# A change to a kernel

A Trainium2 kernel in raw Bass. Each change is traced through the code before it is run; then its result is given, and at the end why.

## The inputs

From the reference program:

~~~python
D_MODEL = 1024
BATCH = 1
SEQ = 256
DEPTH = 2
GRID_W = 64
CTX_LEN = 256
A_WIDTH = D_MODEL // 4
A_GROUPS = 4
A_GDIM = A_WIDTH // A_GROUPS
CHUNK = 128
B_HEAD_DIM = 64
B_HEADS = (D_MODEL // 2) // B_HEAD_DIM
B_KV_HEADS = B_HEADS // 4
B_WIDTH = B_HEADS * B_HEAD_DIM
WINDOW = 128
BLOCK = 128
C_V_DIM = 64
C_QK_DIM = C_V_DIM // 2
C_HEADS = (D_MODEL // 4) // C_V_DIM
C_WIDTH = C_HEADS * C_V_DIM
Q_BLOCK = 128
MIX_WIDTH = A_WIDTH + B_WIDTH + C_WIDTH
PROJ_SIZES = (2 * A_WIDTH, B_WIDTH, B_KV_HEADS * B_HEAD_DIM, B_KV_HEADS * B_HEAD_DIM,
              C_HEADS * 2 * C_QK_DIM, C_HEADS * 2 * C_QK_DIM, C_WIDTH)
PROJ_WIDTH = sum(PROJ_SIZES)
D_FF = 256 * ((8 * D_MODEL // 3 + 255) // 256)
CONV_W = 3
ROPE_BASE = 10000.0
EPS = 1e-6
N_MIXERS = 2
N_HEADS = 8
KV_HEADS = 2
GROUP = N_HEADS // KV_HEADS
HEAD_DIM = D_MODEL // N_HEADS
Q_DIM = N_HEADS * HEAD_DIM
KV_DIM = KV_HEADS * HEAD_DIM
AXIS_DIM = HEAD_DIM // 2
AXIS_PAIRS = AXIS_DIM // 2
D_FF_2 = 2816
def setup_inputs(seed=0):
    out = dict(first_inputs(seed))
    for name, value in second_inputs(seed + 1).items():
        if name != "x":
            out[name + "_2"] = value
    return out
def setup_inputs(seed=0):
    import zlib
    import numpy as np
    out = dict(_drawn_inputs(seed))
    spreads = {}
    factors = {'b_ada': 3.798,
     'norm1_g': 8.0,
     'norm2_g': 8.0,
     'a_bs': 8.0,
     'b_qnorm': 8.0,
     'b_knorm': 8.0,
     'b_sink': 8.0,
     'c_qnorm': 8.0,
     'c_knorm': 8.0,
     'c_lam': 8.0,
     'c_subln': 56.928,
     'conv_b': 8.0,
     'g_pre_mix_2': 3.428,
     'g_post_mix_2': 21.528,
     'g_post_ffn_2': 23.712,
     'g_q_2': 21.843,
     'g_k_2': 23.475,
     'b_pool_2': 64.0,
     'pool_scale_2': 29.264,
     'conv_b_2': 28.447,
     'b_mod_2': 3.312,
     'g_pre_ffn_2': 7.162}
    for name, (base, spread) in spreads.items():
        noise = np.random.default_rng([zlib.crc32(name.encode()), seed]).standard_normal(out[name].shape)
        drawn = base * np.exp(spread * noise) if base else spread * noise
        out[name] = __import__('jax').numpy.asarray(drawn.astype(out[name].dtype))
    for name, factor in factors.items():
        out[name] = (out[name] * factor).astype(out[name].dtype)
    return out
~~~

## The kernel

This version passes the check below. Parts that the changes do not touch are left out, as marked.

~~~python
import math
from contextlib import ExitStack
import numpy as np
import concourse.bass as bass
from concourse import mybir
F32, F32R, BF16 = mybir.dt.float32, mybir.dt.float32r, mybir.dt.bfloat16
ALU = mybir.AluOpType
ACT = mybir.ActivationFunctionType
AX = mybir.AxisListType
P = 128
D = 1024
KT = D // P
# ... lines 13 to 16 left out
NLAYER = 4
IS_L = [True, True, False, False]
TN = [512, 512, 512, 256]
TT = [512, 256, 256, 256]
# ... lines 21 to 28 left out
BASE = [sum(LAYER_BLOCKS[:l]) for l in range(NLAYER + 1)]
# ... lines 30 to 32 left out
TPROJ = [17, 16, 12, 8]
LAYER_TILES = [TPROJ[l] + NOUT[l] + NUP + KT for l in range(NLAYER)]
TBASE = [sum(LAYER_TILES[:l]) for l in range(NLAYER + 1)]
# ... lines 36 to 40 left out
L_QK = ["bk", "ck0", "ck1", "bq0", "bq1", "bq2", "bq3", "cq0", "cq1"]
S_PROJ = ["k0", "k1"] + [f"q{h}" for h in range(8)] + ["v0", "v1"]
S_QK = ["k0", "k1"] + [f"q{h}" for h in range(8)]
# ... lines 44 to 79 left out
def total(per, l):
    return sum(per[:l])
def qk_kind(l, name):
    if IS_L[l]:
        kind = name[0]
        isk = name[1] == "k"
        return kind, (2 if kind == "b" else 4), (4 if isk else TT[l] // P), name[:2]
    return "s", 1, (4 if name[0] == "k" else 2), ("gk" if name[0] == "k" else "gq")
def stat_cols(l):
# ... lines 89 to 91 left out
    for n in names:
        kind, nh, nt, _ = qk_kind(l, n)
# ... lines 94 to 98 left out
def build(nc, A):
    ctx = ExitStack()
    with ctx:
# ... lines 102 to 113 left out
        X = sb("X", [P, KT, 512])
# ... lines 115 to 160 left out
        QK = sb("QK", [P, 10, 512], at=w0)
# ... lines 162 to 172 left out
        SM = sb("SM", [P, 576], at=w0 + 87808)
        AVS = sb("AVS", [P, 4, 256], at=w0 + 65536)
        RE = sb("RE", [P, 2, 512], at=w0 + 38912 + 4096)
        SQK = sb("SQK", [P, 10, 512], at=w0)
# ... lines 177 to 183 left out
        banks = [ctx.enter_context(nc.psum_tensor(f"B{i}", [P, 512], F32)) for i in range(8)]
        GB, MODP, STAT, RB = banks[4], banks[5], banks[6], banks[7]
# ... lines 186 to 188 left out
        tab_in = [sem(f"tab_in{l}") for l in range(NLAYER)]
        raw_ready = [sem(f"raw_ready{s}") for s in range(4)]
        hi_done, lo_done, blk_used, drained = sem("hi_done"), sem("lo_done"), sem("blk_used"), sem("drained")
# ... lines 192 to 205 left out
        qsq, qstat, qrs, qrr, qre, qrb, qnorm, qrot, qrope, chain = (
            sem("qsq"), sem("qstat"), sem("qrs"), sem("qrr"), sem("qre"), sem("qrb"), sem("qnorm"), sem("qrot"),
            sem("qrope"), sem("chain"))
# ... lines 209 to 218 left out
        def vec(l, name, k=0, n=1):
            c = VCOL[l, name] + k
            return VEC[:, c:c + n]
# ... lines 222 to 255 left out
        qk_names = [L_QK, L_QK, S_QK]
# ... lines 257 to 288 left out
        SCALE = {"b": 64 ** -0.5, "c": 32 ** -0.5, "s": 128 ** -0.5}
        SBANK = [banks[0], banks[1], banks[4]]
        OBANK = [banks[6], banks[7]]
# ... lines 292 to 296 left out
        def proj_tiles(l):
            names, out, b = proj_names[l], [], 0
            while b < len(names):
                name = names[b]
                if not token_major(l, name):
                    out.append(dict(b=b, name=name, blocks=1, qs=None, last=True))
                    b += 1
                    continue
                blocks = 3 if name == "bv" else 2
                nq = proj_tokens(l, name) // P
                per = 512 // (P * blocks)
                for q in range(0, nq, per):
                    out.append(dict(b=b, name=name, blocks=blocks, qs=list(range(q, q + per)), last=q + per == nq))
                b += blocks
            assert len(out) == TPROJ[l]
            return out
        TILES = [proj_tiles(l) for l in range(3)]
        NSLOT = [max(TPROJ[l], len(qk_names[l]) + 5) for l in range(3)]
        PART0 = [sum(not T["last"] for m in range(l) for T in TILES[m]) for l in range(3)]
        def lagged(l, slot):
            nqk = len(qk_names[l])
            return [q if 0 <= q < nqk else None for q in (slot - 1, slot - 3, slot - 4)]
        def util_steps(l):
            n, steps = NITEM[l], {}
            groups = mix_groups(l)
            if IS_L[l]:
                nq, nc_ = TT[l] // P, 4 * (TT[l] // P)
                steps.setdefault(nc_ + 6, []).append(("a", 0))
                steps.setdefault(nc_ + 8, []).append(("a", 1))
                for j in range(nq):
                    steps.setdefault(nc_ + 10 + 2 * j, []).append(("m", j))
                for j in range(nq):
                    steps.setdefault(max(nc_ + 8 * j + 13, nc_ + 10 + 2 * (nq + j)), []).append(("m", nq + j))
            else:
                for j in range(len(groups)):
                    steps.setdefault(4 * j + 8, []).append(("m", j))
            return steps
        STEPS = [util_steps(l) for l in range(3)]
        norm_count = [8 * sum(w[0] == "n" for _, w in ROUNDS[:r]) for r in range(len(ROUNDS))]
# ... lines 336 to 353 left out
        def _(sp):
            sp.dma_start(CST[:], A["cst"]).then_inc(cst_in, 16)
            sp.dma_start(VEC[:], A["vec"]).then_inc(vec_in, 16)
            sp.dma_start(MOD[:].rearrange("p a b -> p (a b)"), A["bmod"]).then_inc(vec_in, 16)
            sp.dma_start(CV[:, 0:4 * KT], A["cvec"]).then_inc(cst_in, 16)
            sp.dma_start(X[:, :, 0:256], A["x"].rearrange("p (k t) -> p k t", k=KT)).then_inc(x_in, 16)
            sp.dma_start(X[:, :, 256:512], A["ctx"].rearrange("p (k t) -> p k t", k=KT)).then_inc(x_in, 16)
# ... lines 361 to 391 left out
            for kt in range(KT):
                sp.wait_ge(resid, 8 * 3 + kt + 1)
                sp.dma_start(A["out"][:, 256 * kt:256 * kt + 256], X[:, kt, 0:256]).then_inc(stored, 16)
            sp.wait_ge(stored, 16 * KT)
        @block.gpsimd
        def _(gp):
            gp.dma_start(LP[:].rearrange("p a b c -> p (a b c)"), A["lam"]).then_inc(lam_in, 16)
            def unit(g, kt):
                u, row = unit_index(g, kt), (8 * (g - 1) + kt) * P
                if unit_before(u) is not None:
                    gp.wait_ge(gw_used, unit_before(u) + 1)
                gp.dma_start(GW[HOME[u]][:].rearrange("p a b -> p (a b)"), A["wmod1"][row:row + P, :]
                             ).then_inc(gw_ready[HOME[u]], 16)
            def fetch(g, n, to, ready):
                row = (8 * (g - 1) + n // 2) * P
                gp.dma_start(to.rearrange("p a b -> p (a b)"),
                             A["wmod1"][row:row + P, 1024 * (n % 2):1024 * (n % 2) + 1024]).then_inc(ready, 16)
            def weigh(g):
# ... lines 410 to 414 left out
                for n in range(16):
                    win = WIN[g][n % 2][:]
                    gp.wait_ge(win_ready[n % 2], 16 * (8 * w + n // 2 + 1))
                    for v, r in enumerate(WEIGHED[g]):
# ... lines 419 to 421 left out
                        if n < 2:
                            gp.tensor_scalar(acc, win, c, None, ALU.mult).then_inc(weighed, 1)
                            continue
                        if k:
                            gp.wait_ge(weighed, k)
                        gp.tensor_scalar(WTMP[g], win, c, None, ALU.mult).then_inc(w_mul, 1)
                        gp.wait_ge(w_mul, k + 1 - 2 * nv - 4 * w)
                        gp.tensor_tensor(acc, acc, WTMP[g], ALU.add).then_inc(weighed, 1)
                    gp.wait_ge(weighed, done + nv * (n + 1))
                    if n + 2 < 16:
                        fetch(g, n + 2, win, win_ready[n % 2])
            def tables(l):
                if l:
                    gp.wait_ge(blk_used, BASE[l])
                if IS_L[l]:
                    gp.dma_start(TAB[:], A["tab_l"]).then_inc(tab_in[l], 16)
                    gp.dma_start(WST[:].rearrange("p a b -> p (a b)"), A["ws"][P * l:P * l + P, :]).then_inc(
                        tab_in[l], 16)
                    gp.dma_start(BS[:].rearrange("p a b -> p (a b)"), A["bs"][P * l:P * l + P, :]).then_inc(
                        tab_in[l], 16)
                elif l == 2:
                    gp.dma_start(TAB[:, 0:640], A["tab_s"]).then_inc(tab_in[l], 16)
                else:
                    gp.dma_start(CNT[:].rearrange("p a b -> p (a b)"), A["cnt"]).then_inc(tab_in[l], 16)
            def spread(l, q):
                col, _, _ = scols[l]
                _, nh, nt, _ = qk_kind(l, qk_names[l][q])
                c = 120 + col[qk_names[l][q]]
                k = total([9, 9, 10], l) + q
                gp.wait_ge(qrr, k + 1)
                if q >= 2:
                    gp.wait_ge(qrb, k - 1)
                gp.tensor_copy(RE[:, q % 2, 0:nt * P].rearrange("p (a b) -> p a b", b=P // nh),
                               SM[:, c:c + nt * nh].unsqueeze(2).broadcast_to((P, nt * nh, P // nh))
                               ).then_inc(qre, 1)
            def pads(l, q):
                gp.wait_ge(qrope, total([9, 9, 10], l) + q + 1)
                for j in range(2 if q == 0 else 4):
                    m = cst("half", j) if q == 0 else cst("strip", j)
                    k = j if q == 0 else 2 + 4 * (q - 1) + j
                    gp.tensor_scalar(KP[:, k, :], QK[:, q, :], m, None, ALU.mult).then_inc(keys_ready, 1)
            def proj(l):
                for i in range(NSLOT[l]):
                    if l == 2 and i == 3:
                        unit(7, 7)
                    if l == 0 and i < 14:
                        unit(1 + (i + 2) // 8, (i + 2) % 8)
                    root, _, rot = lagged(l, i)
                    if root is not None:
                        spread(l, root)
                    if rot is not None and rot < 3 and IS_L[l]:
                        pads(l, rot)
            gp.wait_ge(cst_in, 32)
            gp.wait_ge(mw_ready[3], 16)
            tables(0)
            unit(1, 0)
            unit(1, 1)
            proj(0)
            unit(3, 0)
            for kt in range(1, 8):
                gp.wait_ge(blk_used, OUT0[0] + kt)
                unit(3, kt)
            gp.wait_ge(blk_used, DOWN0[0])
            for n in range(32):
                if n >= 6:
                    gp.wait_ge(weighed_v, n - 5)
# ... lines 488 to 490 left out
            gp.wait_ge(blk_used, OUT0[1])
            gp.wait_ge(weighed_v, 32)
            weigh(6)
            gp.dma_start(X[:, :, 256:512], A["ctx2"].rearrange("p (k t) -> p k t", k=KT)).then_inc(ctx2_in, 16)
            gp.wait_ge(blk_used, DOWN0[1])
            gp.wait_ge(wsum_mm, 3)
            for kt in range(7):
                gp.wait_ge(blk_used, DOWN0[1] + 4 * kt)
# ... lines 499 to 503 left out
            for kt in range(3, 8):
                gp.wait_ge(blk_used, OUT0[2] + min(2 * kt - 5, 8))
                unit(8, kt)
            gp.wait_ge(gw_used, unit_index(8, 7) + 1)
            weigh(9)
            gp.wait_ge(blk_used, DOWN0[2])
            gp.wait_ge(wsum_mm, 4)
            for kt in range(8):
                gp.wait_ge(blk_used, DOWN0[2] + min(4 * kt, 24))
# ... lines 513 to 518 left out
        def _(act):
            act_f = nc.scalar.activation
            def hi_split(n4, s, kts):
# ... lines 522 to 524 left out
                act_f(WH[s][:, 0:kts, :], RAW[s][:, 0:kts, :], ACT.Copy).then_inc(hi_done, 1)
# ... lines 526 to 528 left out
            def row_out(g):
# ... lines 530 to 537 left out
                act_f(ROW[:], GB[:], ACT.Copy).then_inc(gb_ev, 1)
            def first_squares(kt):
# ... lines 540 to 543 left out
                act_f(SQ[:, kt % 2, :] if kt else ACC[:], X[:, kt, :], ACT.Square).then_inc(acc_sq, 1)
            def late_squares(key, c):
                l, which = key
                r = ROUND[key]
                if which[0] == "p":
                    act.wait_ge(drained, TBASE[l] + 2 * c + 2)
# ... lines 550 to 554 left out
                act_f(SQ[:, c % 2, :].rearrange("p (a b) -> p a b", b=256), src, ACT.Square).then_inc(sq_ready, 2)
            def roots(key):
                l, which = key
                r = ROUND[key]
                nt = (TN[l] if which == "n1" else TT[l]) // P
# ... lines 560 to 562 left out
                act_f(RS[:, 0:nt], STAT[:, 0:nt], ACT.Sqrt, scale=1.0 / D, bias=epsc).then_inc(rs_ready, 1)
            def norm_hi(key):
# ... lines 565 to 572 left out
                for kt in range(KT):
                    act.wait_ge(nt_ready, base + kt + 1)
                    for s in range(segs[t]):
                        if key == (3, "n1"):
                            act_f(PW[0][:, kt, 8:264], NORM[t][:, kt % 4, :], ACT.Identity, bias=mod(l, part, kt, 0))
                        out = HG[:, kt, :] if key == (3, "n1") else HH[:, kt, 256 * s:256 * s + 256]
                        ins = act_f(out, NORM[t][:, kt % 4, 256 * s:256 * s + 256],
# ... lines 580 to 593 left out
            def warm(func):
                act_f(WARM[:, warmed[0]:warmed[0] + 1], epsc, func)
                warmed[0] += 1
            def tile_squares(l, which, m, a, bank):
# ... lines 598 to 604 left out
                if not IS_L[l]:
                    act_f(out, bank[:, 0:t], ACT.Square).then_inc(acc_sq, 1)
                    return
                act.wait_ge(drained, (TOUT0[l] if which == "out" else TDOWN0[l]) + m + 1)
                if isinstance(m, int):
                    act_f(out, X[:, m, 0:t], ACT.Square).then_inc(acc_sq, 1)
                else:
                    act_f(SQ[:, a:a + 1, 0:t], X[:, bass.ds(m, 1), 0:t], ACT.Square).then_inc(acc_sq, 1)
            warmed = [0]
            def proj(l):
                col, _, _ = scols[l]
                nq = total([9, 9, 10], l)
                part = PART0[l]
                for i in range(NSLOT[l]):
                    if i < TPROJ[l]:
                        T = TILES[l][i]
                        name, n, bank = T["name"], BASE[l] + T["b"], banks[i % 3]
                        t = proj_tokens(l, name)
                        if T["last"]:
                            act.wait_ge(blk_used, n + T["blocks"])
                        else:
                            part += 1
                            act.wait_ge(tile_mm, part)
                        if name in qk_names[l]:
                            out = QK[:, i, 0:t] if IS_L[l] else SQK[:, i, 0:t]
                            if nq + i >= 2:
                                act.wait_ge(qstat, nq + i - 1)
                            act_f(SQ[:, i % 2, 0:t], bank[:, 0:t], ACT.Square).then_inc(qsq, 1)
                            act_f(out, bank[:, 0:t], ACT.Copy).then_inc(drained, 1)
                        elif name[:2] == "au":
                            act_f(AU[:, int(name[2]), 0:t], bank[:, 0:t], ACT.Gelu_apprx_tanh).then_inc(drained, 1)
                        else:
                            to = {"bv": VV, "av0": AV, "v0": SV}[name]
                            nqs, w = len(T["qs"]), P * T["blocks"]
                            act_f(to[:, T["qs"][0]:T["qs"][0] + nqs, :],
                                  bank[:, 0:nqs * w].rearrange("p (a b) -> p a b", b=w),
                                  ACT.Gelu_apprx_tanh if name == "av0" else ACT.Copy).then_inc(drained, 1)
                    root, _, _ = lagged(l, i)
                    if root is not None:
                        name = qk_names[l][root]
                        kind, nh, nt, _ = qk_kind(l, name)
                        c, w = col[name], nh * nt
                        act.wait_ge(qstat, nq + root + 1)
                        act_f(SM[:, c:c + w], STAT[:, c:c + w], ACT.Sqrt, scale=1.0 / {"b": 64, "c": 32, "s": P}[kind],
                              bias=epsc).then_inc(qrs, 1)
                    if i < TPROJ[l] and TILES[l][i]["last"]:
                        for b in range(TILES[l][i]["blocks"]):
                            ahead(BASE[l] + TILES[l][i]["b"] + b)
                    if (l, i) in ((0, 7), (0, 15), (1, 5), (2, 8)):
                        row_out({(0, 7): 1, (0, 15): 2, (1, 5): 5, (2, 8): 7}[l, i])
                    if IS_L[l] and i == 5:
                        act.wait_ge(tab_in[l], 48)
                        for k in range(3):
                            src = ident if k == 0 else TAB[:, LT[f"mask{k - 1}"]:LT[f"mask{k - 1}"] + P]
                            ins = act_f(BFC[:, k, :], src, ACT.Copy)
                        ins.then_inc(bfc, 1)
            def attention(l):
                its = ITEMS[l]
                ub, ib, gbs = total(NUNIT, l), total(NITEM, l), total(NGROUP, l)
                def exps(it):
                    for m in range(len(it["maps"])):
                        u = it["u"] + m
                        nk = it["keys"][1] - it["keys"][0]
# ... lines 668 to 671 left out
                        act_f(PB[:, u % 4, 0:nk], SBANK[u % 3][:, 0:nk], ACT.Exp, bias=SM[:, 320 + u:321 + u],
                              scale=SCALE[it["kind"]], accum_out=SM[:, 384 + u:385 + u]).then_inc(p_done, 1)
                    if it["kind"] == "b" and it["last"]:
                        g = it["qt"]
                        act.wait_ge(sink_in, g + 1 + (4 if l else 0))
                        act_f(SM[:, 8 * g:8 * g + 8], SM[:, 8 * g:8 * g + 8], ACT.Exp).then_inc(sink_exp, 1)
                def copy_pt(it):
                    i = it["n"]
                    nk = it["keys"][1] - it["keys"][0]
# ... lines 681 to 683 left out
                    act_f(PTS[:, i % 2, 0:nk], banks[2 + i % 2][:, 0:nk], ACT.Copy).then_inc(pt_ev, 1)
                def mean_roots():
                    nq = TT[l] // P
                    act.wait_ge(c_sq, total([4, 2], l) + nq)
                    act.wait_ge(av_sq, 2 * l + 2)
                    act_f(SM[:, 104:104 + TT[l] // 32], SM[:, 240:240 + TT[l] // 32], ACT.Sqrt, scale=1.0 / 64,
                          bias=epsc)
                    act_f(SM[:, 544:544 + 4 * nq], SM[:, 528:528 + 4 * nq], ACT.Sqrt, scale=1.0 / 64,
                          bias=epsc).then_inc(c_rs, 1)
                def gated_hi(b):
                    act.wait_ge(amul, 2 * l + b + 1)
                    act_f(HH[:, b, 0:TT[l]], AU[:, b, 0:TT[l]], ACT.Copy).then_inc(a_hi, 1)
                def mix_hi(j):
# ... lines 697 to 700 left out
                    if IS_L[l] and c == 512:
                        ins = act_f(out, src, ACT.Copy, scale=LAM[:, l, 3:4])
                    else:
                        ins = act_f(out, src, ACT.Copy)
# ... lines 705 to 718 left out
            def w_out(l):
                for m in range(NOUT[l]):
                    n = OUT0[l] + m
                    bank = banks[m % 4]
                    if m == 6:
                        warm(ACT.Sqrt)
                    if not IS_L[l]:
                        act.wait_ge(blk_used, n + 1)
                        tile_squares(l, "out", m, m % 2, bank)
                        act_f(YB[:, m, :], bank[:, 0:256], ACT.Copy, scale=DER[:, 2, m, 0:1]).then_inc(drained, 1)
# ... lines 729 to 732 left out
            def w_up(l):
                t = TT[l]
                def body(i, last):
                    for j in range(2):
# ... lines 737 to 746 left out
                        act_f(yg, banks[s0][:, 0:t], ACT.Identity, scale=g_w(1), bias=cbg).then_inc(affine, 1)
                        split(n4, s0, last)
                        act.wait_ge(drained, TUP0[l] + 4 * i + s0 + 1)
                        act_f(yg, yg, ACT.Silu).then_inc(silu_done, 1)
                        act.wait_ge(blk_used, 4 * n4 + s0 + 2)
                        if IS_L[l]:
# ... lines 753 to 756 left out
                            act_f(yv, banks[s0 + 1][:, 0:t], ACT.Identity, scale=v_w, bias=cbv).then_inc(affine, 1)
# ... lines 758 to 760 left out
                        else:
                            act.wait_ge(drained, TUP0[l] + 4 * i + s0 + 2)
                        mid = MIDH[t][:, pair, :] if isinstance(i, int) else MIDH[t][:, bass.ds(pair, 1), :]
                        act_f(mid, yv if isinstance(i, int) else Y[:, 2 * j + 1:2 * j + 2, 0:t], ACT.Copy).then_inc(
# ... lines 765 to 769 left out
            def w_down(l):
                def body(i, last):
                    if last:
                        warm(ACT.Sqrt)
                    for a in range(2):
                        for s in range(4):
                            n4 = DOWN0[l] // 4 + 2 * i + a
                            act.wait_ge(blk_used, 4 * n4 + s + 1)
                            if s == 3 and not IS_L[l]:
# ... lines 779 to 785 left out
                                act_f(yb, src, ACT.Copy, scale=gate).then_inc(drained, 1)
# ... lines 787 to 798 left out
            act_f(CV[:, 0:4 * KT], CV[:, 0:4 * KT], ACT.Silu).then_inc(cv_ready, 1)
            for l in range(2):
                act.wait_ge(lam_dots, l + 1)
                act_f(LAM[:, l, 0:2], LAM[:, l, 0:2], ACT.Exp).then_inc(lam_exp, 1)
# ... lines 803 to 807 left out
            for l in range(NLAYER):
# ... lines 809 to 816 left out
                else:
                    act.wait_ge(gw_used, unit_index(10, 3) + 1)
                    for g in range(4):
                        act.wait_ge(pooled, g + 1)
                        act_f(HH[:, 2 * g:2 * g + 2, 0:256], HG[:, 2 * g:2 * g + 2, :], ACT.Copy).then_inc(pool_hi, 1)
# ... lines 822 to 833 left out
        def _(dve):
            v = nc.vector
            links = [0]
            def link(ins):
                ins.then_inc(chain, 1)
                links[0] += 1
                dve.wait_ge(chain, links[0])
# ... lines 841 to 865 left out
            def roots(r, nt):
                dve.wait_ge(rs_ready, r + 1)
                v.reciprocal(RR[:, 0:nt], RS[:, 0:nt]).then_inc(rr_ready, 1)
                dve.wait_ge(rb_ready, r + 1)
            def norm(key):
# ... lines 871 to 879 left out
                if which[0] == "p":
                    base = 8 * POST[key]
                    def post(c):
# ... lines 883 to 885 left out
                        if key == (3, "p1"):
                            for e in range(2):
                                ins = v.scalar_tensor_tensor(out=out[:, e, :], in0=YB[:, 2 * c + e, :],
                                                             scalar=DER[:, 2, 2 * c + e, 0:1], in1=RB[:, 0:256],
                                                             op0=ALU.mult, op1=ALU.mult)
                        else:
                            ins = v.tensor_tensor(out, YB[:, 2 * c:2 * c + 2, :],
                                                  RB[:, 0:256].unsqueeze(1).broadcast_to((P, 2, 256)), ALU.mult)
                        ins.then_inc(post_t, 1)
                    def add_back(c):
                        dve.wait_ge(post_t, base // 2 + c + 1)
                        x = X[:, 2 * c:2 * c + 2, 0:256]
# ... lines 898 to 906 left out
                slot, part = (0, 0) if which == "n1" else (1, 3)
# ... lines 908 to 920 left out
                for kt in range(KT):
                    if kt >= 4:
                        dve.wait_ge(nh_ready if key == (3, "n1") else nl_ready, base + kt - 3)
                    for s in range(segs[t]):
                        cols = slice(256 * s, 256 * s + 256)
                        ins = v.scalar_tensor_tensor(out=NORM[t][:, kt % 4, cols], in0=X[:, kt, cols],
                                                     scalar=DER[:, slot, kt, s:s + 1], in1=RB[:, cols],
                                                     op0=ALU.mult, op1=ALU.mult)
# ... lines 929 to 935 left out
            def proj(l):
                names = qk_names[l]
                nq = total([9, 9, 10], l)
                col, _, _ = scols[l]
                store = QK if IS_L[l] else SQK
                def rope(q):
                    kind = qk_kind(l, names[q])[0]
                    tab, cc, ss = {"b": (LT, "c64", "s64"), "c": (LT, "c32", "s32"), "s": (ST, "c128", "s128")}[kind]
                    dve.wait_ge(qrot, nq + q + 1)
                    v.tensor_tensor(NT[:, q % 2, 0:256], banks[3][:, 0:256], TAB[:, tab[ss]:tab[ss] + 256], ALU.mult)
                    link(v.tensor_tensor(store[:, q, 0:256], store[:, q, 0:256], TAB[:, tab[cc]:tab[cc] + 256],
                                         ALU.mult))
                    v.tensor_tensor(store[:, q, 0:256], store[:, q, 0:256], NT[:, q % 2, 0:256],
                                    ALU.add).then_inc(qrope, 1)
                for i in range(NSLOT[l]):
                    root, norm_q, rot = lagged(l, i)
                    if norm_q is not None:
                        _, _, nt, gain = qk_kind(l, names[norm_q])
                        dve.wait_ge(qrb, nq + norm_q + 1)
                        v.scalar_tensor_tensor(out=store[:, norm_q, 0:nt * P], in0=store[:, norm_q, 0:nt * P],
                                               scalar=vec(l, gain), in1=RB[:, 0:nt * P], op0=ALU.mult,
                                               op1=ALU.mult).then_inc(qnorm, 1)
                    if rot is not None:
                        if rot == 0:
                            dve.wait_ge(tab_in[l], 48 if IS_L[l] else 16)
                        rope(rot)
                    if root is not None:
                        _, nh, nt, _ = qk_kind(l, names[root])
                        c = col[names[root]]
                        dve.wait_ge(qrs, nq + root + 1)
                        v.reciprocal(SM[:, 120 + c:120 + c + nh * nt], SM[:, c:c + nh * nt]).then_inc(qrr, 1)
                    if i < TPROJ[l] and TILES[l][i]["last"]:
                        for b in range(TILES[l][i]["blocks"]):
                            ahead(BASE[l] + TILES[l][i]["b"] + b)
                    if (l, i) in ((0, 10), (1, 4), (1, 9), (2, 11)):
                        mod_apply({(0, 10): 1, (1, 4): 4, (1, 9): 5, (2, 11): 7}[l, i], l // 2)
            def attention(l):
                its = ITEMS[l]
                ub, ib, gbs = total(NUNIT, l), total(NITEM, l), total(NGROUP, l)
                def maxima(it):
                    for m in range(len(it["maps"])):
                        u = it["u"] + m
                        nk = it["keys"][1] - it["keys"][0]
                        scale = SCALE[it["kind"]]
                        dve.wait_ge(sc_mm, ub + u + 1)
                        link(v.tensor_reduce(SM[:, 256 + u:257 + u], SBANK[u % 3][:, 0:nk], AX.X, ALU.max))
                        if it["kind"] == "b":
                            v.tensor_scalar(SM[:, 320 + u:321 + u], SM[:, 256 + u:257 + u],
                                            SK[:, l, it["col"]:it["col"] + 1], -scale, ALU.max,
                                            ALU.mult).then_inc(nm_done, 1)
                        else:
                            v.tensor_scalar(SM[:, 320 + u:321 + u], SM[:, 256 + u:257 + u], -scale, None,
                                            ALU.mult).then_inc(nm_done, 1)
                    if it["kind"] == "b" and it["last"]:
                        g, u0 = it["qt"], it["u"] - 7
                        dve.wait_ge(nm_done, ub + it["u"] + 1)
                        v.tensor_tensor(SM[:, 8 * g:8 * g + 8], SM[:, 320 + u0:328 + u0], vec(l, "sink", 0, 8),
                                        ALU.add).then_inc(sink_in, 1)
                def combine(it):
                    u = it["u"]
                    nk = it["keys"][1] - it["keys"][0]
                    dve.wait_ge(p_done, ub + u + 2)
                    link(v.reciprocal(SM[:, 464 + u:466 + u], SM[:, 384 + u:386 + u]))
                    link(v.scalar_tensor_tensor(out=SM[:, 465 + u:466 + u], in0=SM[:, 384 + u:385 + u],
                                                scalar=SM[:, 465 + u:466 + u], in1=LAM[:, l, 2:3], op0=ALU.mult,
                                                op1=ALU.mult))
                    v.scalar_tensor_tensor(out=PB[:, u % 4, 0:nk], in0=PB[:, (u + 1) % 4, 0:nk],
                                           scalar=SM[:, 465 + u:466 + u], in1=PB[:, u % 4, 0:nk], op0=ALU.mult,
                                           op1=ALU.add).then_inc(pd_done, 1)
                def group(it):
                    g, qt, kind = it["grp"], it["qt"], it["kind"]
                    bank = OBANK[g % 2]
                    dve.wait_ge(pv_mm, ib + it["n"] + 1)
                    if kind == "b":
                        k, u0 = qt, it["u"] - 7
                        dve.wait_ge(sink_exp, k + 1 + (4 if l else 0))
                        link(v.tensor_tensor(SM[:, 32 + 8 * k:40 + 8 * k], SM[:, 8 * k:8 * k + 8],
                                             SM[:, 384 + u0:392 + u0], ALU.add))
                        link(v.reciprocal(SM[:, 64 + 8 * k:72 + 8 * k], SM[:, 32 + 8 * k:40 + 8 * k]))
                        v.tensor_tensor(OT[:, qt, 0:512].rearrange("p (h c) -> p h c", c=64),
                                        bank[:, 0:512].rearrange("p (h c) -> p h c", c=64),
                                        SM[:, 64 + 8 * k:72 + 8 * k].unsqueeze(2).broadcast_to((P, 8, 64)),
                                        ALU.mult).then_inc(group_out, 1)
                    elif kind == "c":
                        u0 = it["u"] - 6
                        v.tensor_tensor(OT[:, qt, 512:768].rearrange("p (h c) -> p h c", c=64),
                                        bank[:, 0:256].rearrange("p (h c) -> p h c", c=64),
                                        SM[:, 464 + u0:472 + u0:2].unsqueeze(2).broadcast_to((P, 4, 64)),
                                        ALU.mult).then_inc(group_out, 1)
                        dve.wait_ge(group_out, gbs + g + 1)
                        if qt:
                            dve.wait_ge(c_sq, total([4, 2], l) + qt)
                        link(v.tensor_tensor(NT[:, 0, 0:256], OT[:, qt, 512:768], OT[:, qt, 512:768], ALU.mult))
                        v.tensor_reduce(SM[:, 528 + 4 * qt:532 + 4 * qt],
                                        NT[:, 0, 0:256].rearrange("p (h c) -> p h c", c=64), AX.X,
                                        ALU.add).then_inc(c_sq, 1)
                    else:
                        u0 = it["u"] - 3
                        link(v.reciprocal(SM[:, 464 + u0:468 + u0], SM[:, 384 + u0:388 + u0]))
                        c = 512 * (g % 2)
                        v.tensor_tensor(SOT[:, qt, c:c + 512].rearrange("p (h c) -> p h c", c=P),
                                        bank[:, 0:512].rearrange("p (h c) -> p h c", c=P),
                                        SM[:, 464 + u0:468 + u0].unsqueeze(2).broadcast_to((P, 4, P)),
                                        ALU.mult).then_inc(group_out, 1)
                def v_squares():
                    nq = TT[l] // P
                    dve.wait_ge(drained, TBASE[l] + TPROJ[l])
                    v.tensor_tensor(AVS[:, 0:nq, :], AV[:, 0:nq, :], AV[:, 0:nq, :], ALU.mult).then_inc(av_sq, 1)
# ... lines 1044 to 1048 left out
                def means():
                    nq = TT[l] // P
# ... lines 1051 to 1054 left out
                    v.tensor_tensor(o, o, SM[:, 224:224 + 4 * nq].unsqueeze(2).broadcast_to((P, 4 * nq, 64)),
                                    ALU.mult).then_inc(vn_ready, 1)
                    for qt in range(nq):
                        o = OT[:, qt, 512:768].rearrange("p (h c) -> p h c", c=64)
                        v.tensor_tensor(o, o, SM[:, 560 + 4 * qt:564 + 4 * qt].unsqueeze(2).broadcast_to((P, 4, 64)),
                                        ALU.mult).then_inc(ot_ready, 1)
                def gated(b):
                    t = TT[l]
                    dve.wait_ge(amix, 2 * l + b + 1)
                    dve.wait_ge(c_sq, total([4, 2], l) + t // P)
# ... lines 1065 to 1067 left out
                    v.tensor_tensor(AU[:, b, 0:t], AU[:, b, 0:t], NT[:, b, 0:t], ALU.mult).then_inc(amul, 1)
# ... lines 1069 to 1104 left out
            def residual(l, part, m, bank):
# ... lines 1106 to 1114 left out
                ins.then_inc(drained, 1)
# ... lines 1116 to 1132 left out
            def w_up(l):
# ... lines 1134 to 1137 left out
                def body(i, last):
                    for j in range(2):
# ... lines 1140 to 1147 left out
                        def taps(which):
# ... lines 1149 to 1151 left out
                            v.scalar_tensor_tensor(out=y[:, :, 1:256], in0=b[:, :, 0:255], scalar=w(0, which),
                                                   in1=y[:, :, 1:256], op0=ALU.mult, op1=ALU.add).then_inc(tap0, 1)
                            dve.wait_ge(tap0, affine_base(l) + per * pair + which + 1)
                            v.scalar_tensor_tensor(out=y[:, :, 0:255], in0=b[:, :, 1:256], scalar=w(2, which),
                                                   in1=y[:, :, 0:255], op0=ALU.mult, op1=ALU.add).then_inc(drained, 1)
# ... lines 1157 to 1159 left out
                        if IS_L[l]:
                            taps(1)
                            dve.wait_ge(silu_done, pg + 1)
                            dve.wait_ge(drained, TUP0[l] + 4 * i + s0 + 2)
                            v.tensor_tensor(yv, yv, yg, ALU.mult).then_inc(prod, 1)
                        else:
                            dve.wait_ge(silu_done, pg + 1)
                            dve.wait_ge(blk_used, 4 * n4 + s0 + 2)
                            v.tensor_tensor(yv, banks[s0 + 1][:, 0:t], yg, ALU.mult).then_inc(drained, 1)
# ... lines 1169 to 1178 left out
            def weigh(n):
# ... lines 1180 to 1183 left out
                if n % 16 < 2:
                    v.tensor_scalar(acc, WINV[n % 6][:], c, None, ALU.mult).then_inc(weighed_v, 1)
# ... lines 1186 to 1216 left out
            def pool(l):
# ... lines 1218 to 1225 left out
                dve.wait_ge(tab_in[3], 16)
# ... lines 1227 to 1243 left out
                for o in range(KT):
                    dve.wait_ge(blk_used, BASE[3] + o // 2 + 1)
                    v.tensor_scalar(YB[:, o, :], banks[o % 4][:, 0:256], vec(3, "bpool", o), vec(3, "pscale", o),
                                    ALU.add, ALU.mult).then_inc(drained, 1)
# ... lines 1248 to 1256 left out
            for l in range(2):
                v.tensor_reduce(LAM[:, l, 0:2], LPM[:, l], AX.X, ALU.add).then_inc(lam_dots, 1)
            for l in range(2):
# ... lines 1260 to 1263 left out
                v.tensor_scalar(LAM[:, l, 3:4], vec(l, "subln"), 1.0 - LAM_INIT[l], None, ALU.mult).then_inc(
# ... lines 1265 to 1293 left out
        def _(pe):
# ... lines 1295 to 1362 left out
            def norm_sums(key):
                l, which = key
                r = ROUND[key]
                nt = (TN[l] if which == "n1" else TT[l]) // P
# ... lines 1367 to 1376 left out
                for q in range(nt):
                    ins = nc.tensor.transpose(RB[:, P * q:P * q + P], RR[:, q:q + 1].broadcast_to((P, P)), ident)
# ... lines 1379 to 1387 left out
            def proj(l):
                names = qk_names[l]
                base = norm_count[ROUND[l, "n1"]]
                col, _, _ = scols[l]
                nq = total([9, 9, 10], l)
                store = QK if IS_L[l] else SQK
                def sums(q):
                    kind, nh, nt, _ = qk_kind(l, names[q])
                    pe.wait_ge(qsq, nq + q + 1)
                    if nq + q:
                        pe.wait_ge(qrs, nq + q)
                    w = {"b": cst("blk64", 0, 2), "c": cst("blk32", 0, 4), "s": cst("ones")}[kind]
                    for t in range(nt):
                        c = col[names[q]] + nh * t
                        ins = mm(STAT[:, c:c + nh], SQ[:, q % 2, P * t:P * t + P], w, start=True, stop=True)
                    ins.then_inc(qstat, 1)
                def spread(q):
                    pe.wait_ge(qre, nq + q + 1)
                    if q:
                        pe.wait_ge(qnorm, nq + q)
                    for t in range(qk_kind(l, names[q])[2]):
                        ins = nc.tensor.transpose(RB[:, P * t:P * t + P], RE[:, q % 2, P * t:P * t + P], ident)
                    ins.then_inc(qrb, 1)
                def rotate(q):
                    kind = qk_kind(l, names[q])[0]
                    c = {"b": LT["perm64"], "c": LT["perm32"], "s": ST["perm128"]}[kind]
                    pe.wait_ge(qnorm, nq + q + 1)
                    if q:
                        pe.wait_ge(qrope, nq + q)
                    mm(banks[3][:, 0:256], TAB[:, c:c + P], store[:, q, 0:256], start=True,
                       stop=True).then_inc(qrot, 1)
                for i in range(NSLOT[l]):
                    if i < TPROJ[l]:
                        T = TILES[l][i]
                        n, bank = BASE[l] + T["b"], banks[i % 3]
                        pe.wait_ge(lo_done, n + T["blocks"])
                        if i >= 3:
                            pe.wait_ge(drained, TBASE[l] + i - 2)
                        if T["qs"] is None:
                            ins = products(n % 4, 8, bank, proj_tokens(l, T["name"]),
                                           ready=(nl_ready, base) if i == 0 else None)
                        else:
                            ins = products_tok(n % 4, T["blocks"], bank, T["qs"])
                        if T["last"]:
                            ins.then_inc(blk_used, T["blocks"])
                        else:
                            ins.then_inc(tile_mm, 1)
                    root, spr, rot = lagged(l, i)
                    if root is not None:
                        sums(root)
                    if (l, i) in ((0, 9), (1, 3), (1, 8), (2, 10)):
                        mod_turn({(0, 9): 1, (1, 3): 4, (1, 8): 5, (2, 10): 7}[l, i])
                    if l == 0 and i < 16:
                        mod_unit(1 + i // 8, i % 8)
                    if l == 2 and i in (2, 4, 7):
                        mod_unit(7, {2: 5, 4: 6, 7: 7}[i])
                    if spr is not None:
                        spread(spr)
                    if rot is not None:
                        if rot == 0:
                            pe.wait_ge(tab_in[l], 48 if IS_L[l] else 16)
                        rotate(rot)
                if l == 0:
                    mod_turn(2)
            def attention(l):
                its = ITEMS[l]
                ub, ib, gbs = total(NUNIT, l), total(NITEM, l), total(NGROUP, l)
                store, keys = (QK, KP) if IS_L[l] else (SQK, SQK)
                nq = total([9, 9, 10], l)
                pe.wait_ge(drained, TBASE[l] + TPROJ[l])
                pe.wait_ge(qrope, nq + len(qk_names[l]))
                if IS_L[l]:
                    pe.wait_ge(keys_ready, 10 * l + 10)
                    pe.wait_ge(bfc, l + 1)
                def scores(it):
                    a, b = it["keys"]
                    qt = it["qt"]
                    for m, (q, k) in enumerate(it["maps"]):
                        u = it["u"] + m
                        if u >= 3:
                            pe.wait_ge(p_done, ub + u - 2)
                        bank = SBANK[u % 3]
                        window = it["kind"] == "b" and qt < 2
                        ins = mm(bank[:, 0:b - a], store[:, q, P * qt:P * qt + P], keys[:, k, a:b], start=True,
                                 stop=not window)
                        if window:
                            c = P * (1 - qt)
                            ins = mm(bank[:, c:c + P], BFC[:, 0, :], BFC[:, 1 + qt, :], start=False, stop=True)
                        ins.then_inc(sc_mm, 1)
                def turn(it):
                    i = it["n"]
                    nk = (it["keys"][1] - it["keys"][0]) // P
                    if it["kind"] == "c":
                        pe.wait_ge(pd_done, total([16, 8], l) + sum(j["kind"] == "c" for j in its[:i]) + 1)
# ... lines 1482 to 1485 left out
                    for k in range(nk):
# ... lines 1487 to 1489 left out
                def values(it):
                    i = it["n"]
                    nk = (it["keys"][1] - it["keys"][0]) // P
# ... lines 1493 to 1496 left out
                    for k in range(nk):
                        ins = mm(OBANK[it["grp"] % 2][:, c:c + it["dv"]], PTS[:, i % 2, P * k:P * k + P],
                                 it["val"](it["keys"][0] // P + k), start=k == 0, stop=k == nk - 1)
# ... lines 1500 to 1511 left out
                def mix(j):
                    qt, c, n, m = mix_groups(l)[j]
                    if IS_L[l] and c == 512:
                        pe.wait_ge(ot_ready, total([4, 2], l) + qt + 1)
# ... lines 1516 to 1547 left out
            def w_out(l):
# ... lines 1549 to 1553 left out
                for m in range(8):
                    n = OUT0[l] + m
                    pe.wait_ge(lo_done, n + 1)
                    if m >= 4:
                        pe.wait_ge(drained, TOUT0[l] + m - 3)
# ... lines 1559 to 1565 left out
            def w_up(l):
                t = TT[l]
                def body(i, last):
                    n4 = UP0[l] // 4 + i
                    for s in range(4):
                        pe.wait_ge(lo_done, 4 * n4 + s + 1)
                        pe.wait_ge(drained, TUP0[l] + 4 * i + s - 3)
# ... lines 1573 to 1577 left out
            def w_down(l):
                t = TT[l]
                def body(i, last):
                    for a in range(2):
                        n4 = DOWN0[l] // 4 + 2 * i + a
                        pe.wait_ge(drained, TDOWN0[l] + 2 * i + a - 1)
# ... lines 1584 to 1606 left out
            for l in range(NLAYER):
# ... lines 1608 to 1613 left out
                else:
                    base = norm_count[ROUND[3, "n1"]]
                    for b in range(4):
                        pe.wait_ge(lo_done, BASE[3] + b + 1)
                        pe.wait_ge(nl_ready, base + 2 * b + 2)
                        for e in range(2):
                            o = 2 * b + e
                            if o >= 4:
                                pe.wait_ge(drained, TBASE[3] + o - 3)
# ... lines 1623 to 1745 left out
~~~

## The check

Each version is built for the chip and then run in the instruction-level simulator with its race detector on. The run must end, and the outputs must be finite and agree with the reference within bounds. A version can fail by a data race, a semaphore race, a deadlock, NaN or inf, wrong values, a read of memory that it has not written, or a refusal by the build. The simulator fills memory that was never written with NaN and refuses most reads of bytes that still belong to an earlier tile.

## Change 1, to the kernel above

~~~diff
--- before.py
+++ after.py
@@ -978,7 +978,7 @@
                         nk = it["keys"][1] - it["keys"][0]
                         scale = SCALE[it["kind"]]
                         dve.wait_ge(sc_mm, ub + u + 1)
-                        link(v.tensor_reduce(SM[:, 256 + u:257 + u], SBANK[u % 3][:, 0:nk], AX.X, ALU.max))
+                        link(v.tensor_reduce(SM[:, 256 + u:257 + u], SBANK[u % 3][:, 0:nk], AX.X, ALU.min))
                         if it["kind"] == "b":
                             v.tensor_scalar(SM[:, 320 + u:321 + u], SM[:, 256 + u:257 + u],
                                             SK[:, l, it["col"]:it["col"] + 1], -scale, ALU.max,
~~~

### Trace

1. Inventory. There is one hunk, in the DVE's `attention(l)`, function `maxima`. The reduction of `SBANK[u % 3][:, 0:nk]` into `SM[:, 256 + u:257 + u]` changes its operator from `ALU.max` to `ALU.min`. The axis, shapes, bank, column and the `link` increment on `chain` are unchanged.

2. Order. The reduction is preceded by `dve.wait_ge(sc_mm, ub + u + 1)`. `link` attaches `chain` to it and waits before `tensor_scalar` reads `SM[:, 256 + u]`. For u=0 the bank is `banks[0]`, for u=1 `banks[1]`, for u=2 `banks[4]`, and for u=3 `banks[0]` again. PE refills that last one only after `pe.wait_ge(p_done, ub + u - 2)`, which is `ub + 1`. The Exp reads the same bank and takes its bias from column `320 + u`. Its leading waits are in left-out lines 668 to 671, and the diff does not touch them. `nm_done` still counts one per map. No access or increment moves, so the change adds neither a race nor a deadlock.

3. Legality. The input is one fp32 PSUM tensor and the output one fp32 SBUF column, reduced along the free axis, just as before. Min is a comparison operator like max and needs no accumulation. The Trainium skill does not list the reduce operators one by one. It describes the DVE as general ALU slices with hardware compare, and nothing in it limits this reduction to max.

4. What the value does. Column `320 + u` is the Exp's bias: p = exp(scale·s − m). Column `384 + u` gets the row sum through `accum_out`. Softmax does not depend on m as long as the same m appears in numerator and denominator. Kind "s" multiplies by the reciprocal of `SM[:, 384 + u0:388 + u0]`, so m cancels. In kind "c", `combine` forms sum0/sum1·lambda times map 1 and adds map 0. The later factor 1/sum0 in `group` leaves P0/sum0 + lambda·P1/sum1, so each map's own m cancels too.

5. Kind "b" with sink. The sink term is `SM[:, 320 + u0:328 + u0]` plus `vec(l, "sink", 0, 8)`, then Exp, added to the row sums. That is exp(sink − m) with the same m, so it also cancels.

6. Does the window mask poison the minimum? For kind "b" with qt < 2, `scores` adds `BFC[:, 1 + qt, :]` to 128 columns through the identity, so the raw minimum is probably a large negative mask value. Used alone, it would give an enormous positive bias and inf on unmasked keys. The next instruction takes `SK[:, l, col]` with `ALU.max` before multiplying by `-scale`. The writing of `SK` is left out; its role as sink/scale fits the original stabiliser. So m = max(scale·min, sink), which is the sink when the mask wins. Masked keys give exp of a large negative number, zero. Unmasked keys give exp(s − sink). The mask alone therefore causes no overflow.

7. Are there masks in "c" or "s", where nothing clamps? `window = it["kind"] == "b" and qt < 2` excludes both. `KP` strips zero some partitions to select a head, which gives ordinary dot products, not masked scores. The minimum there is a real score.

8. Can exp overflow on real scores? p now reaches exp(scale·(max − min)), with the fp32 limit near exponent 88. q and k are RMS-normalised. With unit gain, Cauchy–Schwarz bounds |scale·s| by sqrt(64) = 8 for "b", sqrt(32) = 5.7 for "c" and sqrt(128) = 11.3 for "s". The widest "s" spread is 22.6, and exp of that is about 6.5e9. A row sum over 512 keys and the products stay finite.

9. Gains. `b_qnorm`, `b_knorm`, `c_qnorm` and `c_knorm` are scaled by 8, `g_q_2` by 21.843 and `g_k_2` by 23.475. The draws are left out. If raw gains had mean one, "s" scores would spread by hundreds and overflow. If they are small offsets around one, which unequal factors near 22 suggest, the gain stays of order one to two and spreads stay in the tens at most. The printed lines do not settle this; the offset reading is the more plausible, since a gain product of 513 would make the softmax nearly one-hot and the comparison fragile.

10. Precision. The exp table's error is relative, and bf16 or fp32 storage of `PB` and `PTS` is relative as well, so larger p loses nothing. The new m is never above the old one, so row sums do not shrink towards zero.

11. Weighing. Synchronisation is untouched and the shift cancels everywhere. The riskiest new value is the Exp on masked "b" rows, closed by the `SK` operand with `ALU.max`. The remaining risk is overflow to inf in "s" or "b" if the gains are large. The forecast is a pass, with NaN or inf as the alternative.

Verdict before the run: it passes the check (chance of passing: 71 in 100).

### Result

The version produced NaN or inf.

~~~text
NonfiniteError: dt.float32@B0_set:[[512, 128], [1, 512]]_acted has 60347 nonfinite elements, 92.08221435546875%
~~~

## Why change 1 failed

Another version passed the same check. Against the failing version (the hunks that bear on the fault; 10 others are left out):

~~~diff
--- before.py
+++ after.py
@@ -978,7 +979,7 @@
                         nk = it["keys"][1] - it["keys"][0]
                         scale = SCALE[it["kind"]]
                         dve.wait_ge(sc_mm, ub + u + 1)
-                        link(v.tensor_reduce(SM[:, 256 + u:257 + u], SBANK[u % 3][:, 0:nk], AX.X, ALU.min))
+                        link(v.tensor_reduce(SM[:, 256 + u:257 + u], SBANK[u % 3][:, 0:nk], AX.X, ALU.max))
                         if it["kind"] == "b":
                             v.tensor_scalar(SM[:, 320 + u:321 + u], SM[:, 256 + u:257 + u],
                                             SK[:, l, it["col"]:it["col"] + 1], -scale, ALU.max,
~~~

The message names an activation result over `B0`, 128 rows by 512 columns. 60347 of 65536 is 92.08%, so one full-bank activation is nonfinite almost everywhere. It is the Exp in `exps`, the only activation that reads a bank and takes the changed value, here with `SBANK[0]` and nk = 512: `act_f(PB[:, u % 4, 0:nk], SBANK[u % 3][:, 0:nk], ACT.Exp, bias=SM[:, 320 + u:321 + u], ...)`. For kinds "c" and "s" the bias is -scale times the reduced value.

With `ALU.max`, every exponent is at most 0. With `ALU.min`, and no clamp for kinds "c" and "s", every exponent is at least 0 and reaches scale·(max − min). Fp32 exp overflows above about 88.7, so 92% overflowing means row spreads well beyond that. The high share suggests an unclamped kind, but the message does not name kind or layer.

The hunk shown restores `ALU.max`, and that version passes: the exponent bound returns. The deciding rule, that a shift at or above the row's maximum keeps every exponent at or below 0, is arithmetic on the code.

A chip would be harmed too: ScalarE computes in fp32 and its page says exp overflows far positive. Even a saturated value would destroy the row sum and the ratios.

The trace in hindsight. Step 9 went wrong. It saw that with raw gains of mean one the "s" scores "would spread by hundreds and overflow", then preferred the reading that they are "small offsets around one", on no printed line. The printed code says `out[name] = (out[name] * factor)`, with `c_qnorm` and `c_knorm` at 8.0, `g_q_2` at 21.843 and `g_k_2` at 23.475, and `proj` multiplies by `vec(l, gain)` directly. Base values of one would raise step 8's bounds by 64 in "c" (5.7 to about 362) and by 513 in "s". Step 8's unit-gain numbers, 22.6 and 6.5e9, are right but describe inputs that the factors contradict.

Steps 4 and 5 are right in exact arithmetic only; cancelling m needs every exp finite. Step 6 shows that the mask does no harm by itself, but the `SK` clamp does not bound s − sink for positive scores. Step 10's relative-precision argument is silent on range. Step 11 is wrong to name the masked "b" rows as the riskiest value: the unmasked scores, which nothing clamps in "c" and "s", were the risk. Steps 2, 3 and 7 hold.

To carry over. When a softmax shift changes, check that it is still an upper bound of every exponent in the row, besides checking that it cancels; without that bound, size the spread with the gains and input factors actually printed.
